# A change to a kernel

A Trainium2 kernel in Tile. Each change is traced through the code before it is run; then its result is given, and at the end why.

## The inputs

From the reference program:

~~~python
D_MODEL = 1024
BATCH = 1
SEQ = 512
DEPTH = 2
N_MIXERS = 2
N_A_LAYERS = (DEPTH + 1) // 2
N_B_LAYERS = DEPTH // 2
HG_EXPAND = 128
HG_HEADS = D_MODEL // HG_EXPAND
HG_KDIM = HG_EXPAND
HG_VDIM = D_MODEL // HG_HEADS
HG_CHUNK = 32
ATT_HEAD_DIM = 128
ATT_HEADS = D_MODEL // ATT_HEAD_DIM
DILATED_GROUPS = ((128, 1), (512, 4), (2048, 16))
N_GROUPS = len(DILATED_GROUPS)
ATT_QKV_COLS = N_GROUPS * 3 * ATT_HEADS * ATT_HEAD_DIM
ROPE_THETA = 500000.0
ROPE_DIM = ATT_HEAD_DIM // 4
D_FF = -(-(8 * D_MODEL) // (3 * 256)) * 256
NORM_EPS = 1e-6
kernel_name = 'hybrid_hgrn2_dilated_attn_block'
_drawn_inputs = setup_inputs
def setup_inputs(seed: int = 0) -> dict:
    key = jax.random.key(seed)
    ks = jax.random.split(key, 16)
    D = D_MODEL
    nrm = jax.random.normal
    x = nrm(ks[0], (BATCH, SEQ, D), jnp.float32)
    c = nrm(ks[1], (BATCH, D), jnp.float32)
    offset = jax.random.randint(ks[2], (BATCH, 1), 0, 1024, dtype=jnp.int32)
    positions = offset + jnp.arange(SEQ, dtype=jnp.int32)[None, :]
    ada_w = nrm(ks[3], (DEPTH, D, 6 * D), jnp.float32) * (0.5 * D ** -0.5)
    ada_b = nrm(ks[4], (DEPTH, 6 * D), jnp.float32) * 0.02
    norm_g = 1.0 + 0.05 * nrm(ks[5], (DEPTH, 4, D), jnp.float32)
    hgrn_w_in = nrm(ks[6], (N_A_LAYERS, D, 4 * D), jnp.float32) * D ** -0.5
    hgrn_lower_bounds = 1.0 + 0.5 * nrm(ks[7], (N_A_LAYERS, D), jnp.float32)
    hgrn_norm_g = 1.0 + 0.05 * nrm(ks[8], (N_A_LAYERS, D), jnp.float32)
    hgrn_w_out = nrm(ks[9], (N_A_LAYERS, D, D), jnp.float32) * D ** -0.5
    attn_w_in = nrm(ks[10], (N_B_LAYERS, D, ATT_QKV_COLS), jnp.float32) * D ** -0.5
    attn_w_out = nrm(ks[11], (N_B_LAYERS, D, D), jnp.float32) * D ** -0.5
    ffn_w_in = nrm(ks[12], (DEPTH, D, 2 * D_FF), jnp.float32) * D ** -0.5
    ffn_w_out = nrm(ks[13], (DEPTH, D_FF, D), jnp.float32) * D_FF ** -0.5
    return {'x': x, 'c': c, 'positions': positions, 'ada_w': ada_w, 'ada_b': ada_b,
            'norm_g': norm_g, 'hgrn_w_in': hgrn_w_in, 'hgrn_lower_bounds': hgrn_lower_bounds,
            'hgrn_norm_g': hgrn_norm_g, 'hgrn_w_out': hgrn_w_out, 'attn_w_in': attn_w_in,
            'attn_w_out': attn_w_out, 'ffn_w_in': ffn_w_in, 'ffn_w_out': ffn_w_out}
def setup_inputs(seed=0):
    import zlib
    import numpy as np
    out = dict(_drawn_inputs(seed))
    spreads = {}
    factors = {}
    for name, (base, spread) in spreads.items():
        noise = np.random.default_rng([zlib.crc32(name.encode()), seed]).standard_normal(out[name].shape)
        drawn = base * np.exp(spread * noise) if base else spread * noise
        out[name] = jnp.asarray(drawn.astype(out[name].dtype))
    for name, factor in factors.items():
        out[name] = (out[name] * factor).astype(out[name].dtype)
    return out
~~~

## The kernel

This version passes the check below. Parts that the changes do not touch are left out, as marked.

~~~python
from contextlib import ExitStack
import numpy as np
import concourse.bass as bass
import concourse.tile as tile
from concourse import mybir
from concourse.masks import make_identity
F32 = mybir.dt.float32
F32R = mybir.dt.float32r
I32 = mybir.dt.int32
AF = mybir.ActivationFunctionType
OP = mybir.AluOpType
AX = mybir.AxisListType
P = 128
S = 512
D = 1024
KT = D // P
NT = S // P
DFF = 2816
NF = DFF // P
NH = 8
EPS = 1e-6
NEG = -1e30
ORDERED = {mybir.EngineType.PE, mybir.EngineType.Activation, mybir.EngineType.DVE, mybir.EngineType.Pool}
SCALE = 128 ** -0.5
TWO_PI = 2.0 * np.pi
# ... lines 26 to 28 left out
MAGIC = 12582912.0
class Stream:
    def __init__(self, nc, pool, items, raws, parts):
        self.nc, self.pool, self.items, self.raws, self.parts = nc, pool, items, raws, parts
        self.loaded = 0
        self.done = 0
        self.raw = {}
        self.ready = []
        self.wpos = [i for i, it in enumerate(items) if it[0] == "w"]
        self.taken = 0
    def _load(self, i):
        kind, src = self.items[i][:2]
        t = self.pool.tile([P, 2048], F32, name=f"raw{i}", tag="raw", bufs=self.raws)
# ... lines 42 to 50 left out
        self.raw[i] = t
    def fill(self):
        while self.loaded < len(self.items) and self.loaded < self.done + self.raws:
            self._load(self.loaded)
            self.loaded += 1
    def process_to(self, end):
        while self.done < end:
# ... lines 58 to 61 left out
            if kind == "w":
                hi = self.pool.tile([P, 2048], F32R, name=f"hi{i}", tag="hi", bufs=self.parts)
                lo = self.pool.tile([P, 2048], F32R, name=f"lo{i}", tag="lo", bufs=self.parts)
# ... lines 65 to 71 left out
    def pieces(self, n, flat=False):
        i = self.done
        t = self.raw.pop(i)
        hi = self.pool.tile([P, 2048], F32R, name=f"hi{i}", tag="hi", bufs=self.parts)
        lo = self.pool.tile([P, 2048], F32R, name=f"lo{i}", tag="lo", bufs=self.parts)
        self.ready.append((hi, lo))
        self.done += 1
        rows = 1 if flat else KT
        size = 2048 // rows // n
        cut = lambda a, k: a.rearrange("p (k c) -> p k c", k=rows)[:, :, k * size:(k + 1) * size]
        def pair(k):
            return (lambda: self.nc.scalar.copy(cut(hi, k), cut(t, k)),
                    lambda: self.nc.vector.tensor_sub(cut(lo, k), cut(t, k), cut(hi, k).bitcast(F32)))
        return [pair(k) for k in range(n)]
    def take(self, ahead=None):
        ahead = self.parts - 1 if ahead is None else ahead
        k = min(self.taken + ahead, len(self.wpos) - 1)
        self.process_to(self.wpos[k] + 1)
        if k == len(self.wpos) - 1:
            self.process_to(len(self.items))
        self.taken += 1
        return self.ready.pop(0)
class Fillers:
    def __init__(self):
        self.at = {}
        self.n = 0
    def add(self, when, fn):
        self.at.setdefault(max(when, self.n), []).append(fn)
    def tick(self):
        for fn in self.at.pop(self.n, []):
            fn()
        self.n += 1
    def drain(self):
        while self.at:
            self.tick()
def block_kernel(tc, x, c, positions, ada_w, ada_b, norm_g, hgrn_w_in, lower, hgrn_norm_g, hgrn_w_out,
                 attn_w_in, attn_w_out, ffn_w_in, ffn_w_out, inv_freq, out):
    nc = tc.nc
    act, dve, pool, pe = nc.scalar, nc.vector, nc.gpsimd, nc.tensor
    x2, out2 = x[0], out[0]
    V4 = lambda t: t.rearrange("p (a b) -> p a b", a=4)
    with ExitStack() as ctx:
        base = ctx.enter_context(tc.tile_pool(name="base", bufs=1))
        wp = ctx.enter_context(tc.tile_pool(name="weights", bufs=1))
        psum = ctx.enter_context(tc.tile_pool(name="psum", bufs=1, space=bass.MemoryType.PSUM))
        dpool = ctx.enter_context(tc.tile_pool(name="scratch", bufs=1, space=bass.MemoryType.DRAM))
        uid = [0]
        def bank(tag):
            uid[0] += 1
            return psum.tile([P, 512], F32, name=f"ps_{tag}{uid[0]}", tag=tag, bufs={"mm": 4, "a": 2, "b": 2}[tag])
        def fresh(p, shape, tag, bufs=1, dt=F32):
            uid[0] += 1
            return p.tile(shape, dt, name=f"{tag}{uid[0]}", tag=tag, bufs=bufs)
        pre = ctx.enter_context(ExitStack())
        sp = pre.enter_context(tc.tile_pool(name="start", bufs=1, side="right"))
        rowsC = sp.tile([8, P], F32, name="rowsC")
        rowsA = sp.tile([96, P], F32, name="rowsA")
        rowsB = sp.tile([80, P], F32, name="rowsB")
        act.dma_start(rowsC, c.rearrange("o (k p) -> (o k) p", p=P))
        act.dma_start(rowsA, ada_b.rearrange("l (v p) -> (l v) p", p=P))
        act.dma_start(rowsB[0:64, :], norm_g.rearrange("l v (k p) -> (l v k) p", p=P))
        act.dma_start(rowsB[64:72, :], hgrn_norm_g.rearrange("o (k p) -> (o k) p", p=P))
        act.dma_start(rowsB[72:80, :], lower.rearrange("o (k p) -> (o k) p", p=P))
        h = base.tile([P, NT, D], F32, name="h")
        for t in range(NT):
            nc.sync.dma_start(h[:, t], x2[t * P:(t + 1) * P, :])
        ident = base.tile([P, P], F32, name="ident")
        make_identity(nc, ident)
        ones = base.tile([P, P], F32, name="ones")
        pool.memset(ones, 1.0)
        expo = base.tile([P, 4], F32, name="expo")
        pool.memset(expo, -0.5)
        causal = base.tile([P, P], F32, name="causal")
        pool.affine_select(causal, ones, [[1, P]], OP.is_ge, 0.0, base=0, channel_multiplier=-1)
        smallB = base.tile([P, 80], F32, name="smallB")
        ngc = lambda l, v: smallB[:, (l * 4 + v) * 8:(l * 4 + v + 1) * 8]
        hng = smallB[:, 64:72]
        adab = base.tile([P, 96], F32, name="adab")
        abc = lambda l, v: adab[:, (l * 6 + v) * 8:(l * 6 + v + 1) * 8]
        cond = base.tile([P, 8], F32, name="cond")
        cs = base.tile([32, 2, S], F32, name="cs")
        cols = base.tile([P, 8, 8], F32, name="cols")
        accs = {}
        gates = {}
        def ada_chunk(l, v, hf, kq):
            both = (l, v) in ((0, 2), (0, 4), (0, 3), (1, 2))
            def run(raw):
                if kq == 0:
                    accs[l, v, hf] = fresh(base, [P, 512], "acc", 2)
                a = accs[l, v, hf]
                r = V4(raw)
                for k in range(2 if both else 4):
                    kt = kq * 4 + k
                    sc = cond[:, kt:kt + 1]
                    if kt == 0:
                        dve.tensor_scalar(a, r[:, k], sc, None, op0=OP.mult)
                    else:
                        dve.scalar_tensor_tensor(a, r[:, k], sc, a, op0=OP.mult, op1=OP.add)
# ... lines 170 to 177 left out
        def ada_item(l, v, hf, kq):
            src = ada_w[l, kq * 512:(kq + 1) * 512, v * D + hf * 512:v * D + (hf + 1) * 512]
            return ("ada", src.rearrange("(k p) n -> p k n", p=P), ada_chunk(l, v, hf, kq))
        def to_col(dst, rows, k):
            jk = fresh(base, [P, P], "diag", 1)
            dve.tensor_tensor_reduce(jk, rows[:, k * P:(k + 1) * P], ident, 1.0, 0.0, OP.mult, OP.add, dst)
        def col_done(l, v, sl):
            dst = cols[:, l * 4 + v - (1 if v > 2 else 0), sl]
            dve.tensor_add(dst, dst, abc(l, v)[:, sl])
            if v in (1, 4):
                dve.scalar_tensor_tensor(dst, dst, 1.0, ngc(l, 0 if v == 1 else 2)[:, sl], op0=OP.add, op1=OP.mult)
        def col_fin(l, v, hf):
            def run(_=None):
                a = accs.pop((l, v, hf))
                for k in range(4):
                    c = l * 4 + v - (1 if v > 2 else 0)
                    to_col(cols[:, c, hf * 4 + k:hf * 4 + k + 1], a, k)
                col_done(l, v, slice(hf * 4, hf * 4 + 4))
            return run
        def row_fin(l, v, hf):
            def run(raw):
                if hf == 0:
                    gates[l, v] = fresh(base, [P, D], "gate", 1)
                g = gates[l, v][:, hf * 512:(hf + 1) * 512]
                dve.tensor_add(g, accs.pop((l, v, hf)), raw[:, 0:512])
                dve.scalar_tensor_tensor(g, g, 1.0, raw[:, 512:D], op0=OP.add, op1=OP.mult)
            return run
        def fin_item(l, v, hf):
            if v not in (2, 5):
                return ("do", None, col_fin(l, v, hf))
            sl = slice(hf * 512, (hf + 1) * 512)
            b = ada_b[l:l + 1, v * D + hf * 512:v * D + (hf + 1) * 512].broadcast_to((P, 512))
            n = norm_g[l, v // 2 if v == 2 else 3:(2 if v == 2 else 4), sl].broadcast_to((P, 512))
            return ("rows", (b, n), row_fin(l, v, hf))
        def ada_seq(*vecs):
            res, last = [], None
            for l, v in vecs:
                for hf in range(2):
                    res.append([ada_item(l, v, hf, 0)])
                    res.append(([fin_item(*last)] if last else []) + [ada_item(l, v, hf, 1)])
                    last = (l, v, hf)
            return res + [[], [fin_item(*last)]]
        def win(w, c0, n=256):
            return ("w", w[:, c0:c0 + n].rearrange("(k p) n -> p k n", p=P))
        def wtok(w, kq, c0):
            return ("w", w[kq * 512:(kq + 1) * 512, c0:c0 + 512].rearrange("(k p) n -> p k n", p=P))
        def wrow(w, j):
            return ("w", w[j * 256:(j + 1) * 256, :].rearrange("(k p) n -> p k n", p=P))
        def weave(ws, others, first, every=1):
            res, o = [], list(others)
            for i, w in enumerate(ws):
                res.append(w)
                if i >= first and (i - first) % every == 0 and o:
                    res += o.pop(0)
            return res + [i for g in o for i in g]
        items = []
        W = hgrn_w_in[0]
# ... lines 235 to 241 left out
        def ffn_ws(l):
            a = []
            for j in range(NF // 2):
                a += [win(ffn_w_in[l], j * 256), win(ffn_w_in[l], DFF + j * 256)]
            return a, [wrow(ffn_w_out[l], j) for j in range(NF // 2)]
# ... lines 247 to 250 left out
        AW = attn_w_in[0]
        def av(g, hf):
            return [wtok(AW, kq, (g * 3 + 2) * D + hf * 512) for kq in range(2)]
        def aqk(g, hd):
            return ("w", tuple(AW[:, (g * 3 + k) * D + hd * P:(g * 3 + k) * D + (hd + 1) * P].rearrange(
                "(k p) n -> p k n", p=P) for k in range(2)))
        at = []
# ... lines 258 to 276 left out
        uh = base.tile([P, KT, S], F32R, name="uh")
        ul = base.tile([P, KT, S], F32R, name="ul")
        def split(hi, lo, src):
            act.copy(hi, src)
            dve.tensor_sub(lo, src, hi.bitcast(F32))
        def three(ps, ah, al, bh, bl, start, stop):
            pe.matmul(ps, ah, bh, start=start, stop=False)
            pe.matmul(ps, ah, bl, start=False, stop=False)
            pe.matmul(ps, al, bh, start=False, stop=stop)
        def block(whi, wlo, c0, width, ps=None, tok=slice(0, S), kts=range(KT)):
            ps = bank("mm") if ps is None else ps
            for kt in kts:
                a = kt * width + c0
                three(ps[:, tok], whi[:, a:a + P], wlo[:, a:a + P], uh[:, kt, tok], ul[:, kt, tok], kt == 0, kt == KT - 1)
            return ps
        def rstd_of(dst, ss, n, pl, k):
            v = fresh(pl, [P, k], "rv", 2)
            dve.tensor_scalar(v, ss, 1.0 / n, EPS, op0=OP.mult, op1=OP.add)
            pool.tensor_tensor(dst, v, expo[:, 0:k], op=OP.pow)
        def norm_rowsX(pl, t):
            xn = fresh(pl, [P, D], "xn", 2)
            ss = fresh(pl, [P, 1], "ss", 2)
            act.activation(xn, h[:, t], AF.Square, accum_out=ss)
            r = fresh(pl, [P, 1], "rr", 2)
            rstd_of(r, ss, D, pl, 1)
            dve.tensor_scalar(xn, h[:, t], r, None, op0=OP.mult)
            return xn
        turns = ctx.enter_context(ExitStack())
        class Turn:
            def __init__(self, side, y0, y1, gate, which=None, spare=0):
                uid[0] += 1
                self.pl = turns.enter_context(tc.tile_pool(name=f"turn{uid[0]}", bufs=1, side=side))
                if spare:
                    fresh(self.pl, [P, spare], "spare", 1)
                self.y, self.gate = (y0, y1), gate
                if which:
                    l, v = which
                    self.A, self.B = cols[:, l * 4 + 2 * v + 1], cols[:, l * 4 + 2 * v]
                self.ss, self.hs, self.yg, self.r, self.xs, self.b, self.u = {}, {}, {}, {}, {}, {}, {}
            def square(self, src, ss):
                junk = fresh(self.pl, [P, 512], "junk", 2, mybir.dt.bfloat16)
                act.activation(junk, src, AF.Square, scale=1.0 / 32, accum_out=ss)
            def sq_y(self, t, k):
                if t not in self.ss:
                    self.ss[t] = fresh(self.pl, [P, 2], "ss", 4)
                self.square(self.y[k][t], self.ss[t][:, k:k + 1])
            def gated(self, t, k):
                self.yg[t, k] = fresh(self.pl, [P, 512], "yg", 6)
                dve.tensor_mul(self.yg[t, k], self.y[k][t], self.gate[:, k * 512:(k + 1) * 512])
            def rstd(self, t, ss):
                v = fresh(self.pl, [P, 1], "rv", 4)
                dve.tensor_scalar(v, ss[t][:, 0:1], ss[t][:, 1:2], EPS, op0=OP.add, op1=OP.add)
                self.r[t] = fresh(self.pl, [P, 1], "rr", 4)
                pool.tensor_tensor(self.r[t], v, expo[:, 0:1], op=OP.pow)
            def r_y(self, t):
                self.rstd(t, self.ss)
            def r_h(self, t):
                self.rstd(t, self.hs)
            def upd(self, t, k):
                c = slice(k * 512, (k + 1) * 512)
                dve.scalar_tensor_tensor(h[:, t, c], self.yg[t, k], self.r[t], h[:, t, c], op0=OP.mult, op1=OP.add)
            def sq_h(self, t, k):
                if t not in self.hs:
                    self.hs[t] = fresh(self.pl, [P, 2], "hs", 4)
                self.square(h[:, t, k * 512:(k + 1) * 512], self.hs[t][:, k:k + 1])
            def upds(self, t):
                for k in range(2):
                    self.upd(t, k)
                    self.sq_h(t, k)
            def xn(self, t):
                self.xs[t] = fresh(self.pl, [P, D], "xn", 2)
                dve.tensor_scalar(self.xs[t], h[:, t], self.r[t], None, op0=OP.mult)
            def flip(self, t, banks):
                self.b[t] = banks
                for kt in range(KT):
                    k = kt % 4
                    pe.transpose(banks[kt // 4][:, k * P:(k + 1) * P], self.xs[t][:, kt * P:(kt + 1) * P], ident)
            def u_of(self, t, q, ks=range(4)):
                if ks[0] == 0:
                    self.u[t, q] = fresh(self.pl, [P, 4, P], "u", 3)
                u, b = self.u[t, q], self.b[t][q]
                for k in ks:
                    kt = q * 4 + k
                    A, B, src = self.A[:, kt:kt + 1], self.B[:, kt:kt + 1], b[:, k * P:(k + 1) * P]
                    if q == 0:
                        act.activation(u[:, k], src, AF.Identity, bias=B, scale=A)
                    else:
                        dve.tensor_scalar(u[:, k], src, A, B, op0=OP.mult, op1=OP.add)
            def parts_of(self, t, q, sub=pool):
                tok = slice(t * P, (t + 1) * P)
                q4 = slice(q * 4, q * 4 + 4)
                act.copy(uh[:, q4, tok], self.u[t, q])
                sub.tensor_sub(ul[:, q4, tok], self.u[t, q], uh[:, q4, tok].bitcast(F32))
        def mixer_out(oT, groups, close, gate, l, side):
            aux = ExitStack()
            oh, ol = [], []
            for n in groups:
                uid[0] += 1
                pp = aux.enter_context(tc.tile_pool(name=f"parts{uid[0]}", bufs=1, side=bass.opposite_side(side)))
# ... lines 376 to 380 left out
            def prods(y, t, kt, w):
                tok = slice(t * P, (t + 1) * P)
                c = slice((kt % 4) * 512, (kt % 4 + 1) * 512)
                three(y, oh[kt][:, tok], ol[kt][:, tok], w[0][:, c], w[1][:, c], kt == 0, kt == KT - 1)
# ... lines 385 to 393 left out
            def mm(t, kts):
                if t not in y1:
                    y1[t] = bank("a")
                for kt in kts:
                    prods(y1[t], t, kt, ws[kt // 4])
# ... lines 399 to 460 left out
                def half(i, th, kts):
                    block(*fw[i // 2], (i % 2) * P, 256, pss[i], slice(th * 256, (th + 1) * 256), kts)
# ... lines 463 to 490 left out
        def rotary(pl):
            pos_i = pl.tile([32, S], I32, name="pos_i")
            invf = pl.tile([32, 1], F32, name="invf")
            sgn = pl.tile([32, 1], F32, name="sgn")
# ... lines 495 to 497 left out
            a0 = pl.tile([32, S], F32, name="a0")
            a1 = pl.tile([32, S], F32, name="a1")
# ... lines 500 to 511 left out
        def ffn(l, first, nxt, side):
            with ExitStack() as fx:
                mx = fx.enter_context(ExitStack())
                mp = mx.enter_context(tc.tile_pool(name=f"mid{l}", bufs=1, side=side))
                midt = mp.tile([P, NF, S], F32, name=f"mid{l}")
                mid = lambda f: midt[:, f]
                with tc.tile_pool(name=f"sg{l}", bufs=1, side=side) as sgp:
                    for j in range(NF // 2):
                        if j == 2 and l == 0:
                            with tc.tile_pool(name="angles", bufs=1, side=bass.opposite_side(side)) as rp:
# ... lines 522 to 535 left out
                roll = fx.enter_context(tc.tile_pool(name=f"roll{l}", bufs=1, side=bass.opposite_side(side)))
# ... lines 537 to 539 left out
                def part(f):
                    oh, ol = fresh(roll, [P, S], "oh", 5, F32R), fresh(roll, [P, S], "ol", 5, F32R)
                    split(oh, ol, mid(f))
                    parts[f] = (oh, ol)
                NJ = NF // 2
                part(0)
                part(1)
                def prods(t, f, w, k, halves=(0, 1)):
                    oh, ol = parts[f]
                    tok = slice(t * P, (t + 1) * P)
                    for n in halves:
                        a = slice(k * D + n * 512, k * D + (n + 1) * 512)
                        three((y0, y1)[n][t], oh[:, tok], ol[:, tok], w[0][:, a], w[1][:, a], f == 0, f == NF - 1)
# ... lines 553 to 564 left out
                def mm(t, ks=range(4)):
                    for k in ks:
                        prods(t, NF - 4 + k, ws[k // 2], k % 2)
                def y_steps(t):
                    n.sq_y(t, 0)
                    n.sq_y(t, 1)
                    n.gated(t, 0)
                    n.r_y(t)
                    n.gated(t, 1)
# ... lines 574 to 595 left out
                with tc.manual_schedule(engines=ORDERED):
# ... lines 597 to 609 left out
                    n.parts_of(0, 0)
                    n.xn(1)
                    n.parts_of(0, 1)
                    mm(3, (0, 1))
# ... lines 614 to 625 left out
                    n.parts_of(1, 1)
                    n.xn(2)
                    mm(3, (2, 3))
                    y_steps(3)
# ... lines 630 to 639 left out
                    n.parts_of(2, 1)
                    n.xn(3)
                    v_prod(vw, 1, range(8))
                    n.flip(3, [bank("mm"), bank("b")])
# ... lines 644 to 651 left out
                    v_prod(vw, 2, range(8))
                    v_prod(vw, 3, range(8))
                turns.close()
        first, vraw = {}, {}
        Wv = hgrn_w_in[0][:, 2 * D:3 * D].rearrange("(k p) n -> p k n", p=P)
        for e in range(KT):
            for v in (1, 0):
                first[v, e] = fresh(sp, [P, KT, P], "first", 5)
                src = ada_w[0, :, v * D + e * P:v * D + (e + 1) * P]
                nc.sync.dma_start(first[v, e], src.rearrange("(k p) n -> p k n", p=P))
            if e % 2 == 0:
                vraw[e // 2] = fresh(wp, [P, 2, D], "raw", 2)
            nc.sync.dma_start(vraw[e // 2][:, e % 2], Wv[:, e])
        xnT = sp.tile([P, KT, S], F32, name="xnT")
        vhi = [fresh(wp if q < 3 else sp, [P, 2, D], "hi", 3 if q < 3 else 1, F32R) for q in range(4)]
        vlo = [fresh(wp if q < 3 else sp, [P, 2, D], "lo", 3 if q < 3 else 1, F32R) for q in range(4)]
        sums = bank("b")
        vbanks = {}
        def rows_to(dst, rows, n):
            b = bank("a")
            pe.transpose(b[:, 0:n], rows, ident[0:n, 0:n])
            dve.tensor_copy(dst, b[:, 0:n])
        xns, flips = {}, {}
        def x_norm(t):
            ss = fresh(sp, [P, 1], "ss", 2)
            junk = fresh(sp, [P, D], "junk", 1, mybir.dt.bfloat16)
            act.activation(junk, h[:, t], AF.Square, scale=1.0 / 32, accum_out=ss)
            v = fresh(sp, [P, 1], "rv", 2)
            dve.tensor_scalar(v, ss, EPS, None, op0=OP.add)
            r = fresh(sp, [P, 1], "rr", 2)
            pool.tensor_tensor(r, v, expo[:, 0:1], op=OP.pow)
            xns[t] = fresh(sp, [P, D], "xn", 2)
            dve.tensor_scalar(xns[t], h[:, t], r, None, op0=OP.mult)
        def x_flip(t, q):
            flips[t, q] = bank("mm")
            for k in range(4):
                pe.transpose(flips[t, q][:, k * P:(k + 1) * P], xns[t][:, (q * 4 + k) * P:(q * 4 + k + 1) * P], ident)
        def x_evac(t, q):
            dst, src = xnT[:, q * 4:q * 4 + 4, t * P:(t + 1) * P], V4(flips.pop((t, q)))
            if q == 0:
                act.copy(dst, src)
            else:
                dve.tensor_copy(dst, src)
        accs_of = {}
        def acc_steps(e, v, n):
            if n == 0:
                return
            a = accs_of[v, e] = fresh(sp, [P, P], "facc", 2)
            for kt in range(n):
                if kt == 0:
                    dve.tensor_scalar(a, first[v, e][:, kt], cond[:, kt:kt + 1], None, op0=OP.mult)
                else:
                    dve.scalar_tensor_tensor(a, first[v, e][:, kt], cond[:, kt:kt + 1], a, op0=OP.mult, op1=OP.add)
        def sum_steps(e, v, n):
            dst = sums[:, 2 * e + v:2 * e + v + 1]
            for kt in range(n, KT):
                pe.matmul(dst, first[v, e][:, kt], cond[:, kt:kt + 1], start=kt == n, stop=kt == KT - 1 and n == 0)
            if n:
                pe.matmul(dst, accs_of[v, e], ones[:, 0:1], start=n == KT, stop=True)
        def col_steps(e, v):
            dst = cols[:, v, e:e + 1]
            dve.tensor_add(dst, sums[:, 2 * e + v:2 * e + v + 1], abc(0, v)[:, e:e + 1])
            if v == 1:
                dve.scalar_tensor_tensor(dst, dst, 1.0, ngc(0, 0)[:, e:e + 1], op0=OP.add, op1=OP.mult)
        def u_steps(e, sub):
            act.activation(uh[:, e], xnT[:, e], AF.Identity, bias=cols[:, 0, e:e + 1], scale=cols[:, 1, e:e + 1])
            dve.tensor_scalar(xnT[:, e], xnT[:, e], cols[:, 1, e:e + 1], cols[:, 0, e:e + 1], op0=OP.mult, op1=OP.add)
            sub.tensor_sub(ul[:, e], xnT[:, e], uh[:, e].bitcast(F32))
        def w_hi(e):
            act.copy(vhi[e // 2][:, e % 2], vraw[e // 2][:, e % 2])
        def w_lo(e, sub):
            sub.tensor_sub(vlo[e // 2][:, e % 2], vraw[e // 2][:, e % 2], vhi[e // 2][:, e % 2].bitcast(F32))
        def v_pass(e, which, hf, t):
            tok = slice(t * P, (t + 1) * P)
            a = (ul if which == 1 else uh)[:, e, tok]
            w = (vlo if which == 2 else vhi)[e // 2][:, e % 2, hf * 512:(hf + 1) * 512]
            pe.matmul(vbanks[hf, t], a, w, start=e == 0 and which == 0, stop=e == KT - 1 and which == 2)
        def by_dve(e):
            return 0 if e < 2 else 6
        with tc.manual_schedule(engines=ORDERED):
            warm = fresh(sp, [P, 1], "warm", 1)
            act.activation(warm, ones[:, 0:1], AF.Sigmoid)
            cT = fresh(sp, [P, 8], "cT", 1)
            rows_to(cT, rowsC, 8)
            x_norm(0)
            act.activation(cond, cT, AF.Sigmoid)
            dve.tensor_mul(cond, cond, cT)
            x_flip(0, 0)
            x_flip(0, 1)
            rows_to(adab, rowsA, 96)
            x_norm(1)
            x_evac(0, 0)
            x_evac(0, 1)
            x_flip(1, 0)
            x_flip(1, 1)
            rows_to(smallB, rowsB, 80)
            x_norm(2)
            x_evac(1, 0)
            x_evac(1, 1)
# ... lines 751 to 757 left out
            x_flip(3, 0)
            sum_steps(0, 0, 0)
            x_flip(3, 1)
            x_evac(3, 0)
            w_hi(0)
            col_steps(0, 0)
            u_steps(0, dve)
            w_lo(0, dve)
            x_evac(3, 1)
            for hf in range(2):
                for t in range(NT):
                    if (hf, t) != (1, 3):
                        vbanks[hf, t] = bank("mm" if hf == 0 else "ab"[t // 2])
            tiles = list(vbanks)
            for e in range(KT):
                for i in tiles:
                    v_pass(e, 0, *i)
                for i in tiles:
                    v_pass(e, 1, *i)
                if e + 1 < KT:
                    n = by_dve(e + 1)
                    sum_steps(e + 1, 1, n)
# ... lines 780 to 782 left out
                    col_steps(e + 1, 0)
                    u_steps(e + 1, pool)
                    w_lo(e + 1, dve if e == 0 else pool)
                if e + 2 < KT:
                    acc_steps(e + 2, 1, by_dve(e + 2))
                    acc_steps(e + 2, 0, by_dve(e + 2))
                for i in tiles:
                    v_pass(e, 2, *i)
                if e == KT - 2:
                    vbanks[1, 3] = bank("b")
                    for k in range(KT - 2):
                        for which in range(3):
                            v_pass(k, which, 1, 3)
            for k in (KT - 2, KT - 1):
                for which in range(3):
                    v_pass(k, which, 1, 3)
        st.fill()
        lbt = sp.tile([P, 4, 8], F32, name="lbt")
        low = smallB[:, 72:80]
        dve.tensor_sub(lbt[:, 0], low, low)
        tc.keep_in_program_order(act.activation(lbt[:, 1], lbt[:, 0], AF.Exp))
        dve.reciprocal(lbt[:, 2], lbt[:, 1])
        dve.tensor_mul(lbt[:, 2], lbt[:, 2], lbt[:, 1])
        lb = base.tile([P, 8], F32, name="lb")
        dve.tensor_sub(lb, lbt[:, 2], lbt[:, 2])
        omlb = base.tile([P, 8], F32, name="omlb")
        dve.tensor_scalar(omlb, lb, -1.0, 1.0, op0=OP.mult, op1=OP.add)
        pre.close()
        hx = ctx.enter_context(ExitStack())
        vp = hx.enter_context(tc.tile_pool(name="h_v", bufs=1))
        otp = hx.enter_context(tc.tile_pool(name="h_ot", bufs=1))
        oT = [otp.tile([P, S], F32, name=f"oT_h{hd}") for hd in range(NH)]
        cx = hx.enter_context(ExitStack())
        qp = cx.enter_context(tc.tile_pool(name="h_q", bufs=1))
        cp = cx.enter_context(tc.tile_pool(name="h_core", bufs=1))
        sb = cx.enter_context(tc.tile_pool(name="h_brief", bufs=1))
        sc = cx.enter_context(tc.tile_pool(name="h_briefest", bufs=1))
        v_tok = vp.tile([P, NT, D], F32, name="v_tok")
        head = sc.tile([P, S], F32, name="head")
        pool.memset(head, 0.0)
        def tok_proj(dst, c0, view, ticks=()):
            ws = [st.take(), st.take(1)]
            for t in range(NT):
                ps = bank("mm")
                for kt in range(KT):
                    whi, wlo = ws[kt // 4]
                    w = slice((kt % 4) * 512, (kt % 4 + 1) * 512)
                    three(ps, view(uh[:, kt])[t], view(ul[:, kt])[t], whi[:, w], wlo[:, w], kt == 0, kt == KT - 1)
                act.copy(dst[:, t, c0:c0 + 512], ps)
                if t in ticks:
                    fl.tick()
        nat = lambda a: [a[:, t * P:(t + 1) * P] for t in range(NT)]
        res = lambda a: [a.rearrange("p (l r) -> p r l", r=4)[:, t] for t in range(NT)]
        for (hf, t), b in vbanks.items():
            act.copy(v_tok[:, t, hf * 512:(hf + 1) * 512], b)
        C16 = lambda a: a.rearrange("p (c t) -> p c t", t=32)
        B44 = lambda a: a.rearrange("p (b c t) -> p b c t", b=4, c=4)
        def head_prep(hd, T, K, Q):
            g = {}
            act.activation(T, T, AF.Identity, scale=omlb[:, hd:hd + 1], bias=lb[:, hd:hd + 1])
            act.activation(K, K, AF.Copy, scale=omlb[:, hd:hd + 1])
            dve.tensor_copy(C16(head)[:, :, 0:1], C16(T)[:, :, 0:1])
            dve.tensor_scalar(C16(T)[:, :, 0:1], C16(T)[:, :, 0:1], 0.0, None, op0=OP.mult)
            bb = fresh(sc, [P, S], "bb", 1)
            dve.tensor_tensor_scan(bb, T, head, 0.0, op0=OP.mult, op1=OP.add)
            dec = fresh(cp, [P, 16], "dec", 2)
            dve.tensor_copy(dec, C16(bb)[:, :, 31])
            qd = fresh(sb, [P, S], "qd", 2)
            ki = fresh(sc, [P, S], "ki", 2)
            ke = T
            dve.reciprocal(ki, bb)
            dve.tensor_mul(ki, ki, K)
            dve.tensor_mul(qd, bb, Q)
            dve.tensor_tensor(C16(ke), C16(ki), dec.unsqueeze(2).broadcast_to((P, 16, 32)), op=OP.mult)
            d4 = dec.rearrange("p (b c) -> p b c", c=4)
            f = fresh(cp, [P, 4, 4], "fpre", 2)
            s = fresh(cp, [P, 4, 4], "fsuf", 2)
            tot = fresh(cp, [P, 4, 1], "ftot", 2)
            f64 = fresh(cp, [P, 4, 4], "f64", 2)
            dve.tensor_copy(f[:, :, 0:1], ones[:, 0:4].unsqueeze(2))
            dve.tensor_copy(f[:, :, 1:2], d4[:, :, 0:1])
            dve.tensor_mul(f[:, :, 2:3], d4[:, :, 0:1], d4[:, :, 1:2])
            dve.tensor_mul(f[:, :, 3:4], f[:, :, 2:3], d4[:, :, 2:3])
            dve.tensor_copy(s[:, :, 3:4], ones[:, 0:4].unsqueeze(2))
            dve.tensor_copy(s[:, :, 2:3], d4[:, :, 3:4])
            dve.tensor_mul(s[:, :, 1:2], d4[:, :, 2:3], d4[:, :, 3:4])
            dve.tensor_mul(s[:, :, 0:1], s[:, :, 1:2], d4[:, :, 1:2])
            dve.tensor_mul(tot, s[:, :, 0:1], d4[:, :, 0:1])
            dve.tensor_copy(f64, ones[:, 0:16].rearrange("p (b c) -> p b c", c=4))
            dve.tensor_copy(f64[:, :, 0:1], d4[:, :, 1:2])
            dve.tensor_copy(f64[:, :, 3:4], d4[:, :, 2:3])
            bc = lambda a: a.unsqueeze(3).broadcast_to((P, 4, a.shape[2], 32))
            q128 = fresh(cp, [P, S], "q128", 2)
            k128 = fresh(sb, [P, S], "k128", 2)
            m64 = fresh(sc, [P, S], "m64", 2)
            pool.tensor_tensor(B44(k128), B44(ke), bc(s), op=OP.mult)
            dve.tensor_tensor(B44(m64)[:, :, 0:2], B44(ke)[:, :, 0:2], bc(f64[:, :, 0:2]), op=OP.mult)
            dve.tensor_tensor(B44(m64)[:, :, 2:4], B44(qd)[:, :, 2:4], bc(f64[:, :, 2:4]), op=OP.mult)
            pool.tensor_tensor(B44(q128), B44(qd), bc(f), op=OP.mult)
            g.update(qd=qd, ki=ki, ke=ke, q128=q128, k128=k128, m64=m64, tot=tot, hd=hd)
            return g
        def core_a(g):
            a = bank("a")
            for b in range(NT):
                o = b * P
                qd, ki, ke, m64 = g["qd"], g["ki"], g["ke"], g["m64"]
                pe.matmul(a[:, o:o + P], ki[:, o:o + P], qd[:, o:o + P], start=True, stop=True)
                for s in (0, 64):
                    pe.matmul(a[s:s + 32, o + s + 32:o + s + 64], ke[:, o + s:o + s + 32],
# ... lines 892 to 901 left out
        def core_b(g):
            hs = slice(g["hd"] * P, (g["hd"] + 1) * P)
            kv = bank("b")
            for b in range(NT - 1):
                pe.matmul(kv[:, b * P:(b + 1) * P], g["k128"][:, b * P:(b + 1) * P], v_tok[:, b, hs], start=True, stop=True)
            sts = fresh(cp, [P, 3, P], "state", 1)
            dve.tensor_copy(sts[:, 0], kv[:, 0:P])
            for b in (1, 2):
                dve.scalar_tensor_tensor(sts[:, b], sts[:, b - 1], g["tot"][:, b], kv[:, b * P:(b + 1) * P],
                                         op0=OP.mult, op1=OP.add)
            g["sts"] = sts
# ... lines 913 to 929 left out
        def core_d(g):
            hd = g["hd"]
            tb = bank("a")
            for b in range(NT):
                pe.transpose(tb[:, b * P:(b + 1) * P], g["on"][:, b * P:(b + 1) * P], ident)
            act.activation(oT[hd], tb, AF.Copy, scale=hng[:, hd:hd + 1])
        def gate_pair(p):
            whi, wlo = st.take()
            for k in range(2):
                ps = block(whi, wlo, k * P, 256)
                sg = fresh(qp, [P, S], "Q", 2)
                act.activation(sg, ps, AF.Sigmoid)
                dve.tensor_mul(sg, sg, ps)
                fl.add(fl.n + (2 if p < 3 else 4),
                       lambda hd=2 * p + k, sg=sg: dve.tensor_mul(oT[hd], oT[hd], sg))
                fl.tick()
            if p == 3:
                fl.drain()
        LAG = 2
        fl.n = 0
        for p in range(4):
            tiles = []
            whi, wlo = st.take()
            for k in range(2):
                ps = block(whi, wlo, k * P, 256)
                T = fresh(sb, [P, S], "T", 3)
                K = fresh(sc, [P, S], "K", 2)
# ... lines 957 to 961 left out
            for k in range(2):
                ps = block(whi, wlo, k * P, 256)
                Q = fresh(qp, [P, S], "Q", 2)
# ... lines 965 to 981 left out
        first = mixer_out(oT, (4, 3, 1), hx.close, gates.pop((0, 2)), 0, "left")
        hx, cx = ExitStack(), ExitStack()
        oT, V = [], []
        scr = dpool.tile([NH, 2, S, 2], F32, name="scr")
        heads = {}
        L4 = lambda a: a.rearrange("p (l r) -> p r l", r=4)
        def open_attention():
            ctx.enter_context(hx)
            otp = hx.enter_context(tc.tile_pool(name="a_ot", bufs=1))
            oT.extend(otp.tile([P, S], F32, name=f"oT_a{hd}") for hd in range(NH))
            hx.enter_context(cx)
            vp = cx.enter_context(tc.tile_pool(name="a_v", bufs=1))
            V.extend(vp.tile([P, NT, 512], F32, name=f"V{g}") for g in range(3))
            banks = {}
            def v_prod(ws, t, kts):
                if t not in banks:
                    banks[t] = bank("mm")
                for kt in kts:
                    w = slice((kt % 4) * 512, (kt % 4 + 1) * 512)
                    three(banks[t], nat(uh[:, kt])[t], nat(ul[:, kt])[t], ws[kt // 4][0][:, w], ws[kt // 4][1][:, w],
                          kt == 0, kt == KT - 1)
                if kts[-1] == KT - 1:
                    act.copy(V[0][:, t], banks[t])
            return v_prod
        ffn(0, first, ((1, 0), open_attention), "right")
        ap = cx.enter_context(tc.tile_pool(name="a_core", bufs=1))
        mk = cx.enter_context(tc.tile_pool(name="a_short", bufs=1))
        maskN = mk.tile([P, 256], F32, name="maskN")
        maskR = mk.tile([P, 256], F32, name="maskR")
        tmpx = ExitStack()
        mt = tmpx.enter_context(tc.tile_pool(name="a_masks", bufs=1))
        zero = mt.tile([P, P], F32, name="zero")
# ... lines 1014 to 1018 left out
        lq = mt.tile([P, P], I32, name="lq")
        pool.iota(lq, [[1, P]], base=P, channel_multiplier=-1)
        dve.tensor_scalar(lq, lq, 3, None, op0=OP.bitwise_and)
        lqf = mt.tile([P, P], F32, name="lqf")
# ... lines 1023 to 1093 left out
        def weights_of(own, other):
            M = fresh(ap, [P, NT], "wM", 2)
# ... lines 1096 to 1107 left out
        def merge(hd):
            st_ = heads[hd]
            wR = weights_of(st_["sR"], st_["oR"])
            for r in range(NT):
                dve.tensor_scalar(st_["PR"][:, r], st_["PR"][:, r], wR[:, r:r + 1], None, op0=OP.mult)
            wN = weights_of(st_["sN"], st_["oN"])
            for t in range(NT):
                lo = 0 if t else P
                dve.tensor_scalar(st_["PN"][:, t, lo:256], st_["PN"][:, t, lo:256], wN[:, t:t + 1], None, op0=OP.mult)
        def flip(src, ts, half):
            b = bank("a")
            for t in ts:
                pe.transpose(b[:, t * P:(t + 1) * P], src[:, t, half * P:(half + 1) * P], ident)
            pt = fresh(ap, [P, S], "pt", 2)
            lo = ts[0] * P
            if half:
                act.copy(pt[:, lo:], b[:, lo:])
            else:
                dve.tensor_copy(pt[:, lo:], b[:, lo:])
            return pt
        def flips_r(hd):
            st_ = heads[hd]
            st_["p1"] = flip(st_["PR"], range(4), 0)
            st_["p2"] = flip(st_["PR"], range(4), 1)
        def flips_n(hd):
            st_ = heads[hd]
            st_["p0"] = flip(st_["PN"], range(1, 4), 0)
            st_["pn"] = flip(st_["PN"], range(4), 1)
        def pv_r(hd):
            st_ = heads[hd]
            hs = slice((hd % 4) * P, (hd % 4 + 1) * P)
            b = bank("b")
            for r in range(NT):
                sl = slice(r * P, (r + 1) * P)
                pe.matmul(b[:, sl], V[1][:, r, hs], st_["p1"][:, sl], start=True, stop=False)
                pe.matmul(b[:, sl], V[2][:, r, hs], st_["p2"][:, sl], start=False, stop=True)
            act.copy(L4(oT[hd]), V4(b))
        def pv_n(hd):
            st_ = heads.pop(hd)
            hs = slice((hd % 4) * P, (hd % 4 + 1) * P)
            b = bank("b")
            for t in range(NT):
                sl = slice(t * P, (t + 1) * P)
                pe.matmul(b[:, sl], V[0][:, t, hs], st_["pn"][:, sl], start=True, stop=t == 0)
                if t:
                    pe.matmul(b[:, sl], V[0][:, t - 1, hs], st_["p0"][:, sl], start=False, stop=True)
            dve.tensor_add(oT[hd], oT[hd], b)
# ... lines 1155 to 1177 left out
        first = mixer_out(oT, (2, 4, 2), hx.close, gates.pop((1, 2)), 1, "left")
        ffn(1, first, None, "right")
_INS = ['x', 'c', 'positions', 'ada_w', 'ada_b', 'norm_g', 'hgrn_w_in', 'hgrn_lower_bounds', 'hgrn_norm_g',
        'hgrn_w_out', 'attn_w_in', 'attn_w_out', 'ffn_w_in', 'ffn_w_out']
TC_ARGS = dict(schedule_with_timeline_sim=True)
_OUTS = [((1, S, D), 'float32')]
def _inv_freq():
    f = (500000.0 ** (-np.arange(0, 32, 2, dtype=np.float64) / 32)).astype(np.float32)
    return np.concatenate([f, f]).reshape(32, 1)
def kernel(**inputs):
# ... lines 1188 to 1195 left out
    for name, a in arrays.items():
        args.append(nc.dram_tensor(name, a.shape, mybir.dt.from_np(a.dtype), kind="ExternalInput").ap())
    for i, (shape, dtype) in enumerate(_OUTS):
        args.append(nc.dram_tensor(f"out_{i}_dram", shape, mybir.dt.from_np(np.dtype(dtype)), kind="ExternalOutput").ap())
# ... lines 1200 to 1204 left out
~~~

## The check

Each version is built for the chip and then run in the instruction-level simulator with its race detector on. The run must end, and the outputs must be finite and agree with the reference within bounds. A version can fail by a data race, a semaphore race, a deadlock, NaN or inf, wrong values, a read of memory that it has not written, or a refusal by the build. The simulator fills memory that was never written with NaN and refuses most reads of bytes that still belong to an earlier tile. Tile gives a tile its slot at its first write; tiles of one tag take their slots in the order in which the code first writes them, while other ready work may be reordered; a deadlock over slots is found when the kernel is built. The race detector takes semaphore waits and drains, with what follows from them, as order. Queue order serves between TensorE's matmuls and transposes, except in the row-tile case below; on another engine it does not order a compute instruction's write after an earlier compute instruction's read, whatever the distance. It also counts as data races, when nothing orders them, two engines on one PSUM bank and 32-partition quadrant, reads included; two matmuls from different row tiles of one tiling mode into one bank and quadrant; and two Pool instructions in which different Q7 cores both read or both write the same 16 partitions, the cores being counted from each operand's start partition. A wait on an engine's compute instruction covers its earlier compute instructions. Most reads of SBUF or PSUM bytes last written under another tensor's name are refused, padding included.

## Change 1, to the kernel above

~~~diff
--- before.py
+++ after.py
@@ -127,11 +127,7 @@
         rowsC = sp.tile([8, P], F32, name="rowsC")
         rowsA = sp.tile([96, P], F32, name="rowsA")
         rowsB = sp.tile([80, P], F32, name="rowsB")
-        act.dma_start(rowsC, c.rearrange("o (k p) -> (o k) p", p=P))
-        act.dma_start(rowsA, ada_b.rearrange("l (v p) -> (l v) p", p=P))
-        act.dma_start(rowsB[0:64, :], norm_g.rearrange("l v (k p) -> (l v k) p", p=P))
-        act.dma_start(rowsB[64:72, :], hgrn_norm_g.rearrange("o (k p) -> (o k) p", p=P))
-        act.dma_start(rowsB[72:80, :], lower.rearrange("o (k p) -> (o k) p", p=P))
+        nc.sync.dma_start(rowsC, c.rearrange("o (k p) -> (o k) p", p=P))
         h = base.tile([P, NT, D], F32, name="h")
         for t in range(NT):
             nc.sync.dma_start(h[:, t], x2[t * P:(t + 1) * P, :])
@@ -143,6 +139,10 @@
         pool.memset(expo, -0.5)
         causal = base.tile([P, P], F32, name="causal")
         pool.affine_select(causal, ones, [[1, P]], OP.is_ge, 0.0, base=0, channel_multiplier=-1)
+        pool.dma_start(rowsA, ada_b.rearrange("l (v p) -> (l v) p", p=P))
+        pool.dma_start(rowsB[0:64, :], norm_g.rearrange("l v (k p) -> (l v k) p", p=P))
+        pool.dma_start(rowsB[64:72, :], hgrn_norm_g.rearrange("o (k p) -> (o k) p", p=P))
+        pool.dma_start(rowsB[72:80, :], lower.rearrange("o (k p) -> (o k) p", p=P))
         smallB = base.tile([P, 80], F32, name="smallB")
         ngc = lambda l, v: smallB[:, (l * 4 + v) * 8:(l * 4 + v + 1) * 8]
         hng = smallB[:, 64:72]
@@ -652,11 +652,15 @@
                     v_prod(vw, 2, range(8))
                     v_prod(vw, 3, range(8))
                 turns.close()
+        hx = ctx.enter_context(ExitStack())
+        vp = hx.enter_context(tc.tile_pool(name="h_v", bufs=1))
+        v_tok = vp.tile([P, NT, D], F32, name="v_tok")
         first, vraw = {}, {}
+        xns = [fresh(sp, [P, KT, P], "first", 6) for _ in range(NT)]
         Wv = hgrn_w_in[0][:, 2 * D:3 * D].rearrange("(k p) n -> p k n", p=P)
         for e in range(KT):
             for v in (1, 0):
-                first[v, e] = fresh(sp, [P, KT, P], "first", 5)
+                first[v, e] = fresh(sp, [P, KT, P], "first", 6)
                 src = ada_w[0, :, v * D + e * P:v * D + (e + 1) * P]
                 nc.sync.dma_start(first[v, e], src.rearrange("(k p) n -> p k n", p=P))
             if e % 2 == 0:
@@ -671,21 +675,19 @@
             b = bank("a")
             pe.transpose(b[:, 0:n], rows, ident[0:n, 0:n])
             dve.tensor_copy(dst, b[:, 0:n])
-        xns, flips = {}, {}
+        flips = {}
         def x_norm(t):
             ss = fresh(sp, [P, 1], "ss", 2)
-            junk = fresh(sp, [P, D], "junk", 1, mybir.dt.bfloat16)
-            act.activation(junk, h[:, t], AF.Square, scale=1.0 / 32, accum_out=ss)
+            act.activation(xns[t], h[:, t].rearrange("p (a b) -> p a b", a=KT), AF.Square, scale=1.0 / 32, accum_out=ss)
             v = fresh(sp, [P, 1], "rv", 2)
             dve.tensor_scalar(v, ss, EPS, None, op0=OP.add)
             r = fresh(sp, [P, 1], "rr", 2)
             pool.tensor_tensor(r, v, expo[:, 0:1], op=OP.pow)
-            xns[t] = fresh(sp, [P, D], "xn", 2)
-            dve.tensor_scalar(xns[t], h[:, t], r, None, op0=OP.mult)
+            dve.tensor_scalar(xns[t], h[:, t].rearrange("p (a b) -> p a b", a=KT), r, None, op0=OP.mult)
         def x_flip(t, q):
             flips[t, q] = bank("mm")
             for k in range(4):
-                pe.transpose(flips[t, q][:, k * P:(k + 1) * P], xns[t][:, (q * 4 + k) * P:(q * 4 + k + 1) * P], ident)
+                pe.transpose(flips[t, q][:, k * P:(k + 1) * P], xns[t][:, q * 4 + k], ident)
         def x_evac(t, q):
             dst, src = xnT[:, q * 4:q * 4 + 4, t * P:(t + 1) * P], V4(flips.pop((t, q)))
             if q == 0:
@@ -714,9 +716,10 @@
             if v == 1:
                 dve.scalar_tensor_tensor(dst, dst, 1.0, ngc(0, 0)[:, e:e + 1], op0=OP.add, op1=OP.mult)
         def u_steps(e, sub):
+            u = fresh(sp, [P, S], "u", 2)
             act.activation(uh[:, e], xnT[:, e], AF.Identity, bias=cols[:, 0, e:e + 1], scale=cols[:, 1, e:e + 1])
-            dve.tensor_scalar(xnT[:, e], xnT[:, e], cols[:, 1, e:e + 1], cols[:, 0, e:e + 1], op0=OP.mult, op1=OP.add)
-            sub.tensor_sub(ul[:, e], xnT[:, e], uh[:, e].bitcast(F32))
+            dve.tensor_scalar(u, xnT[:, e], cols[:, 1, e:e + 1], cols[:, 0, e:e + 1], op0=OP.mult, op1=OP.add)
+            sub.tensor_sub(ul[:, e], u, uh[:, e].bitcast(F32))
         def w_hi(e):
             act.copy(vhi[e // 2][:, e % 2], vraw[e // 2][:, e % 2])
         def w_lo(e, sub):
@@ -726,8 +729,20 @@
             a = (ul if which == 1 else uh)[:, e, tok]
             w = (vlo if which == 2 else vhi)[e // 2][:, e % 2, hf * 512:(hf + 1) * 512]
             pe.matmul(vbanks[hf, t], a, w, start=e == 0 and which == 0, stop=e == KT - 1 and which == 2)
+        lb = base.tile([P, 8], F32, name="lb")
+        omlb = base.tile([P, 8], F32, name="omlb")
+        def lower_bounds():
+            lbt = sp.tile([P, 3, 8], F32, name="lbt")
+            low = smallB[:, 72:80]
+            dve.tensor_sub(lbt[:, 0], low, low)
+            act.activation(lbt[:, 1], lbt[:, 0], AF.Exp)
+            act.activation(warm, ones[:, 0:1], AF.Sigmoid)
+            dve.reciprocal(lbt[:, 2], lbt[:, 1])
+            dve.tensor_mul(lbt[:, 2], lbt[:, 2], lbt[:, 1])
+            dve.tensor_sub(lb, lbt[:, 2], lbt[:, 2])
+            dve.tensor_scalar(omlb, lb, -1.0, 1.0, op0=OP.mult, op1=OP.add)
         def by_dve(e):
-            return 0 if e < 2 else 6
+            return 0 if e < 2 else 5
         with tc.manual_schedule(engines=ORDERED):
             warm = fresh(sp, [P, 1], "warm", 1)
             act.activation(warm, ones[:, 0:1], AF.Sigmoid)
@@ -783,6 +798,8 @@
                     col_steps(e + 1, 0)
                     u_steps(e + 1, pool)
                     w_lo(e + 1, dve if e == 0 else pool)
+                if e == 2:
+                    lower_bounds()
                 if e + 2 < KT:
                     acc_steps(e + 2, 1, by_dve(e + 2))
                     acc_steps(e + 2, 0, by_dve(e + 2))
@@ -796,20 +813,10 @@
             for k in (KT - 2, KT - 1):
                 for which in range(3):
                     v_pass(k, which, 1, 3)
+            for (hf, t), b in vbanks.items():
+                act.copy(v_tok[:, t, hf * 512:(hf + 1) * 512], b)
         st.fill()
-        lbt = sp.tile([P, 4, 8], F32, name="lbt")
-        low = smallB[:, 72:80]
-        dve.tensor_sub(lbt[:, 0], low, low)
-        tc.keep_in_program_order(act.activation(lbt[:, 1], lbt[:, 0], AF.Exp))
-        dve.reciprocal(lbt[:, 2], lbt[:, 1])
-        dve.tensor_mul(lbt[:, 2], lbt[:, 2], lbt[:, 1])
-        lb = base.tile([P, 8], F32, name="lb")
-        dve.tensor_sub(lb, lbt[:, 2], lbt[:, 2])
-        omlb = base.tile([P, 8], F32, name="omlb")
-        dve.tensor_scalar(omlb, lb, -1.0, 1.0, op0=OP.mult, op1=OP.add)
         pre.close()
-        hx = ctx.enter_context(ExitStack())
-        vp = hx.enter_context(tc.tile_pool(name="h_v", bufs=1))
         otp = hx.enter_context(tc.tile_pool(name="h_ot", bufs=1))
         oT = [otp.tile([P, S], F32, name=f"oT_h{hd}") for hd in range(NH)]
         cx = hx.enter_context(ExitStack())
@@ -817,7 +824,6 @@
         cp = cx.enter_context(tc.tile_pool(name="h_core", bufs=1))
         sb = cx.enter_context(tc.tile_pool(name="h_brief", bufs=1))
         sc = cx.enter_context(tc.tile_pool(name="h_briefest", bufs=1))
-        v_tok = vp.tile([P, NT, D], F32, name="v_tok")
         head = sc.tile([P, S], F32, name="head")
         pool.memset(head, 0.0)
         def tok_proj(dst, c0, view, ticks=()):
@@ -833,8 +839,6 @@
                     fl.tick()
         nat = lambda a: [a[:, t * P:(t + 1) * P] for t in range(NT)]
         res = lambda a: [a.rearrange("p (l r) -> p r l", r=4)[:, t] for t in range(NT)]
-        for (hf, t), b in vbanks.items():
-            act.copy(v_tok[:, t, hf * 512:(hf + 1) * 512], b)
         C16 = lambda a: a.rearrange("p (c t) -> p c t", t=32)
         B44 = lambda a: a.rearrange("p (b c t) -> p b c t", b=4, c=4)
         def head_prep(hd, T, K, Q):
~~~

### Trace

1. The hunks, in the diff's order.
- Hunk 1: the load of `rowsC` moves to `nc.sync`. The other four row loads leave the ACT queue.
- Hunk 2: `rowsA` and the three pieces of `rowsB` load from `pool`, after `affine_select`.
- Hunk 3: `h_v` and `v_tok` open before the prologue. Four `xns` tiles are made with tag `first`, and that tag goes from 5 to 6 buffers.
- Hunk 4: `x_norm` and `x_flip` use `xns[t]` as `[P, 8, 128]`. Tags `junk` and `xn` go.
- Hunk 5: `u_steps` writes a new tile `u` (2 buffers) in place of overwriting `xnT`.
- Hunk 6: `lower_bounds()` is added, `lb` and `omlb` are made earlier, and `by_dve` gives 5 in place of 6.
- Hunk 7: `lower_bounds()` is called at `e == 2`.
- Hunks 8 to 10: the copies of `vbanks` into `v_tok` move into the manual schedule. The old bounds block and the old openings go.

2. Row loads. Are all rows still written before `rows_to` reads them? `rowsC` has 8 rows, `rowsA` 96, and `rowsB` gets 0:64, 64:72 and 72:80, which makes 80. Sources and destinations are F32, so nothing is cast, and a Pool-issued plain DMA is legal. Tile places the waits between these loads and the transposes. This closes with `rowsB[72:80, :]`, the last piece.

3. `v_tok` placement. Does the new tile clash with `sp`? `sp` is on `side="right"`, while `h_v` takes the default side, so `pre.close()` can free the right side with `h_v` still open. The only writers of `v_tok` are the moved `act.copy` lines.

4. Space in the prologue, in bytes per partition. Base: `h`, `uh`, `ul` 49152; `ident`, `ones`, `causal` 1536; `cs`, `acc` x2, `gate` 12288; `diag` 512; small ones 1088. That makes 64576. Weights: with the printed counts, 2 + 3 + 3 tiles of 8192 make 65536. `sp`: rows 1536, `first` 24576, `xnT` 16384, fourth `hi` and `lo` 16384, `u` 4096, `facc` 1024, small ones about 352. That makes 64352. `v_tok` adds 16384. The total is 210848 against about 208 KiB. What is visible fits, with about 2 KiB left; allocations in the omitted lines cannot be added.

5. Tag `first`. Which tile gets which slot? The tile() calls come as four `xns`, then sixteen `first[v, e]`. A slot goes to a tile at its first write, though, not at the call. `xns = [fresh(sp, [P, KT, P], "first", 6) for _ in range(NT)]` writes nothing. The writes in code order are:
- in the loop over `e`, `nc.sync.dma_start(first[v, e], ...)`, sixteen times: (1,0), (0,0), (1,1), (0,1), (1,2), (0,2), (1,3), ... (0,7);
- later, in `x_norm(0)`, `act.activation(xns[t], ...)`.

So `xns[0]` is the 17th first write of the tag, `xns[1]` the 18th, and `xns[3]` the 20th. The six slots go to (1,0), (0,0), (1,1), (0,1), (1,2), (0,2). The seventh write, `first[1, 3]`, needs (1,0) released. The 17th needs eleven of the `first[v, e]` tiles released.

6. Can any `first[v, e]` be released before `xns[0]` is written? Its readers are `sum_steps` on PE and `acc_steps` on DVE. Both take `cond[:, kt:kt + 1]`. Inside `manual_schedule(engines=ORDERED)` the printed ACT order is `warm`, then `x_norm(0)`'s Square into `xns[0]`, then `act.activation(cond, cT, AF.Sigmoid)`. `cond` therefore stands behind the Square. The DVE multiply into `cond` also follows the DVE write of `xns[0]`. On PE, `x_flip(0, 0)`, which reads `xns[0]`, precedes `sum_steps(0, 0, 0)`.

The circle is: Square into `xns[0]` waits for a slot of `first`; the slot waits for a reader of `first[1, 0]`; that reader waits for `cond`; `cond` stands behind the Square on ACT.

7. Could the scheduler escape by giving `xns[0]` a slot early? The rule that tiles of one tag are first written in code order excludes it. A greedy view gives no relief either: the six DMAs have no input from compute and come earlier in the code, so they fill the six slots while Square still needs `h[:, 0]`. SP is outside `ORDERED`, but that does not move a first write of the same tag behind `xns`. The omitted lines 751 to 757 stand after `x_norm(2)`, so a reader in them would still need `cond`, behind the Square.

8. Did the older code have this circle? `xns[t]` had its own tag `xn` with 2 buffers and `junk` had its own, so Square took no slot of `first`. The first releases then came from steps that needed `cond` and the DMA. The circle comes from hunk 3 alone.

9. `x_norm` and `x_flip` shapes. `h[:, t]` viewed with `a=KT` is `[128, 8, 128]`, matching `xns[t]`. `xns[t][:, q * 4 + k]` is `[128, 128]`, columns (4q+k)·128 onwards as before. The DVE overwrite of `xns[t]` after the ACT Square is a tracked dependency across engines. These values are right.

10. `u_steps`. `u` is `[P, 512]`, written by DVE and read by `sub.tensor_sub` into `ul[:, e]`. Two slots alternate over eight trips, each freed by the subtraction of its own trip. `xnT` is now only read after `x_evac`. This closes with `sub.tensor_sub(ul[:, e], u, ...)`.

11. `by_dve` at 5. `acc_steps` covers kt 0 to 4 and `sum_steps` kt 5 to 7, then the `ones` matmul adds the accumulated part. `start=kt == n` holds at kt = 5 and `stop` stays on the last matmul. Eight terms are covered once each.

12. `lower_bounds()`. `warm` is bound before the call at `e == 2`. `smallB` was written by `rows_to(smallB, rowsB, 80)`. Planes 0 to 2 of `lbt` are written before they are read, and `lb` comes out 0 and `omlb` 1, as before. Exp and Sigmoid are both plain ACT functions.

13. `vbanks` copies. They stand after the last `v_pass`, and each bank is read by ACT once its matmuls are complete, through tracked waits. No new bank is opened.

14. Weighing. The space, the shapes, the sums and the bounds hold on the printed lines. The circle of step 6 is met on every schedule and before any value is computed, because Tile must find slots while building. The forecast is that the build stops with a deadlock over the slots of tag `first`, at the first write of `xns[0]`.

Verdict before the run: it deadlocks (chance of passing: 6 in 100).

### Result

The version deadlocked.

~~~text
DeadlockException: Deadlock detected!
Tile first13_125 (needed by I-126, InstDMACopy from kernel.py::665) is waiting for a slot of tag 'first' of pool 'start' (bufs=6); all of that tag's slots are held by first10_119, first11_121, first5_108, first6_110, first8_114, first9_116.
Tile raw17_134 (needed by I-135, InstDMACopy from kernel.py::668) is waiting for a slot of tag 'raw' of pool 'weights' (bufs=2); all of that tag's slots are held by raw12_123, raw7_112.
If the tiles on a line above must be live at the same time, raise bufs= for their tag or give some of them another tag.
  line 1204, in kernel: with tile.TileContext(nc, **TC_ARGS) as tc:
~~~

## Trying a fix

Step 6 found this circle. `first13` is `first[1, 3]`; the six holders are `first[1, 0]` to `first[0, 2]`. `raw17` is `vraw[2]`, blocked likewise: `w_hi` stands behind the Square. The repair must write `xns` before the loads, keeping the shared slots.

~~~diff
--- before.py
+++ after.py
@@ -658,4 +658,6 @@
         first, vraw = {}, {}
         xns = [fresh(sp, [P, KT, P], "first", 6) for _ in range(NT)]
+        for t in range(NT):
+            pool.memset(xns[t][:, 0, 0:1], 0.0)
         Wv = hgrn_w_in[0][:, 2 * D:3 * D].rearrange("(k p) n -> p k n", p=P)
         for e in range(KT):
~~~

The four memsets claim four slots first; `first[1, 0]` and `first[0, 0]` take the other two, enough for the first column sums. `first[1, 1]` then waits only for the flips of `xns[0]`, which need no ada weights. Square overwrites each memset column under a tracked wait, and no space is added. The risk is a left-out prologue line that reads a later `first` tile before the flips, or a fault hidden behind the deadlock. Chance of passing: 85 in 100.

The patched version passed the check.

The run confirms that claiming the slots early removes the deadlock; it was not run on a chip. The patch cures the fault, but four tiny writes hold slots, so two `first` tiles instead of six can load before `xns[0]` is released. "The repair must write `xns` before the loads" is too strong: with six slots, two loads may come first. Splitting the loading loop around the `x_norm` calls is another possible repair.

## Why change 1 failed

Tile gives a tile its slot at its first write, and within a tag those writes come in code order; this stated rule decides the case, because the `fresh(...)` calls for `xns` write nothing. Before the change, separate tags `junk` and `xn` kept the norm's writes out of the queue for the weight tiles, so `cond` could be made however far the loads had run.

On a chip. The build stops while the instructions are being ordered, so no program exists and nothing reaches a chip.

The trace in hindsight. The forecast of a deadlock was right, and steps 5 and 6 decided it. One statement in step 14 is false: the stop is put "at the first write of `xns[0]`", whereas the message reports the seventh write of the tag, which step 5 had itself placed. The last sentence of step 8 is also false: hunk 3 alone only makes the `xns` tiles, and hunk 4 makes the Square write them, so the circle needs both. The trace omitted the wait on tag `raw`. The space total of step 4 recounts to 210848 bytes against about 208 KiB; its doubt about omitted allocations is settled by the patched version, which keeps the same tiles and passes. The Pool row loads, `u`, `by_dve` at 5, `lower_bounds()` and the moved copies also stand in it.

To carry over. When tiles are moved into a tag already used by a prefetch loop, list the tag's first writes in code order, not its tile() calls. Then check that each write past the tag's buffer count can get a slot whose release depends, through data or an engine's fixed order, neither on that write nor on a later one in the list.
